# A change to a kernel

A Trainium2 kernel in raw Bass. Each change is traced through the code before it is run; then its result is given, and at the end why.

## The inputs

From the reference program:

~~~python
D_MODEL = 1024
BATCH = 1
SEQ = 512
DEPTH = 1
N_META = 16
D_SSD = D_MODEL
D_CONF = D_MODEL
D_MIX = D_SSD + D_CONF
SSD_HEADDIM = 64
SSD_HEADS = D_SSD // SSD_HEADDIM
SSD_GROUPS = 4
SSD_HPG = SSD_HEADS // SSD_GROUPS
SSD_STATE = 128
SSD_CONV = 4
SSD_CHUNK = 128
D_XBC = D_SSD + 2 * SSD_GROUPS * SSD_STATE
CONF_KERNEL = 31
D_IN = D_SSD + D_XBC + SSD_HEADS + 2 * D_CONF
PEER_HEADS = 8
PEER_NKEYS = 128
PEER_EXPERTS = PEER_NKEYS * PEER_NKEYS
PEER_DKEY = 256
PEER_TOPK = 16
PEER_BLOCK = 256
EPS = 1e-5
HEAD_DIM = 64
N_Q_HEADS = 8
N_KV_HEADS = 2
Q_REP = N_Q_HEADS // N_KV_HEADS
ATTN_WIDTH = N_Q_HEADS * HEAD_DIM
KV_WIDTH = N_KV_HEADS * HEAD_DIM
WINDOW = 128
ATTN_BLOCK = 128
N_GMLP_GROUPS = 8
GMLP_WIDTH = D_MODEL - ATTN_WIDTH
GMLP_GROUP_DIM = GMLP_WIDTH // N_GMLP_GROUPS
CHUNK = 128
MIX_WIDTH = ATTN_WIDTH + GMLP_WIDTH
IN_WIDTH = ATTN_WIDTH + 2 * KV_WIDTH + 2 * GMLP_WIDTH
N_EXPERTS = 32
TOP_K = 4
D_FF = D_MODEL
SWIGLU_LIMIT = 7.0
SWIGLU_ALPHA = 1.702
def setup_inputs(seed=0):
    out = dict(first_inputs(seed))
    for name, value in second_inputs(seed + 1).items():
        if name != "x":
            out[name + "_2"] = value
    return out
def setup_inputs(seed=0):
    import zlib
    import numpy as np
    out = dict(_drawn_inputs(seed))
    spreads = {}
    factors = {'ssd_conv_b': 2.778,
     'ssd_D': 10.657,
     'conf_conv_b': 3.146,
     'conf_ln_g': 2.779,
     'conf_ln_b': 5.152,
     'b_in_2': 3.62,
     'sinks_2': 49.815,
     'ln_v_g_2': 6.527,
     'ln_v_b_2': 24.121,
     'b_spatial_2': 4.153,
     'b_router_2': 4.347,
     'b_gate_2': 8.0,
     'b_up_2': 8.0,
     'b_down_2': 6.364,
     'ln2_b_2': 2.852,
     'ssd_norm_w': 2.751,
     'norm_ffn_w': 2.884,
     'b_out_2': 2.699}
    for name, (base, spread) in spreads.items():
        noise = np.random.default_rng([zlib.crc32(name.encode()), seed]).standard_normal(out[name].shape)
        drawn = base * np.exp(spread * noise) if base else spread * noise
        out[name] = __import__('jax').numpy.asarray(drawn.astype(out[name].dtype))
    for name, factor in factors.items():
        out[name] = (out[name] * factor).astype(out[name].dtype)
    return out
~~~

## The kernel

This version passes the check below. Parts that the changes do not touch are left out, as marked.

~~~python
from contextlib import ExitStack
import concourse.bass as bass
from concourse import mybir
F32 = mybir.dt.float32
F32R = mybir.dt.float32r
I32 = mybir.dt.int32
U32 = mybir.dt.uint32
BF16 = mybir.dt.bfloat16
ACT = mybir.ActivationFunctionType
ALU = mybir.AluOpType
AX = mybir.AxisListType
P = 128
D = 1024
KD = D // P
T = 512
# ... lines 16 to 28 left out
PH = 8
TOPK = 16
NK = 128
ds = bass.ds
def chained(eng, sem, start=0):
# ... lines 34 to 39 left out
class Stage:
    def __init__(self, nc, name):
        self.nc, self.name, self.ctx, self.sems = nc, name, ExitStack(), []
# ... lines 43 to 45 left out
    def __exit__(self, *a):
        if a[0] is None:
            self.nc.clear_and_free_semaphores(self.sems)
            self.nc.all_engine_barrier()
        return self.ctx.__exit__(*a)
    def sb(self, name, shape, dt=F32):
        return self.ctx.enter_context(self.nc.sbuf_tensor(f"{self.name}_{name}", shape, dt))
    def ps(self, name, shape, dt=F32):
        return self.ctx.enter_context(self.nc.psum_tensor(f"{self.name}_{name}", shape, dt))
    def sem(self, name):
        self.sems.append(self.nc.alloc_semaphore(f"{self.name}_{name}"))
        return self.sems[-1]
# ... lines 58 to 159 left out
def stage_project(nc, c, a):
# ... lines 161 to 173 left out
    RING = 4
    with Stage(nc, "proj") as s:
# ... lines 176 to 214 left out
        def pair(job):
# ... lines 216 to 219 left out
        with s.block() as block:
# ... lines 221 to 243 left out
            def _(pe):
                def project_dt():
                    pe.wait_ge(dt_low, 1)
                    pe.wait_ge(*released(DT_JOB - 4))
                    for m in range(M + 1):
                        n, at = (META, 0) if m == 0 else (P, META + (m - 1) * P)
                        out = ps[0:n, 7, 16 * m:16 * m + 16]
                        for k in range(KD):
                            hi, lo = c.u_hi[:, k, at:at + n], c.u_lo[:, k, at:at + n]
                            pe.matmul(out, hi, wdt_hi[:, k, :], start=(k == 0), stop=False)
                            pe.matmul(out, hi, wdt_lo[:, k, :], start=False, stop=False)
                            mm = pe.matmul(out, lo, wdt_hi[:, k, :], start=False, stop=(k == KD - 1))
                    mm.then_inc(dt_done, 1)
                for n in range(JOBS):
# ... lines 258 to 263 left out
                    for k in range(KD):
                        hi, lo = w_hi[:, n % RING, k, :], w_lo[:, n % RING, k, :]
                        for left, right in ((hi, c.u_hi), (hi, c.u_lo), (lo, c.u_hi)):
                            for h in range(2):
                                mm = pe.matmul(ps[:, 2 * (n % 4) + h, 0:HALF], left, right[:, k, h * HALF:(h + 1) * HALF],
                                               start=(k == 0 and left is hi and right is c.u_hi),
                                               stop=(k == KD - 1 and left is lo))
# ... lines 271 to 279 left out
            def _(act):
# ... lines 281 to 296 left out
                for n in range(JOBS):
# ... lines 298 to 304 left out
                    if kind == "a":
                        if i >= 2:
                            act.wait_ge(conv_end, i - 1)
                        act.activation(halves(gated[:, i % 2, pad:]), pair(n), ACT.Copy).then_inc(a_out, 1)
                    elif kind == "g":
                        if i >= 2:
                            act.wait_ge(g_ready, i - 1)
                        act.activation(halves(sg[:, i % 2, :]), pair(n), ACT.Sigmoid).then_inc(sig, 1)
                    elif kind == "x":
                        if i >= 4:
                            act.wait_ge(conv_out, i - 3)
                        act.activation(halves(raw[:, i % 4, CONV - 1:]), pair(n), ACT.Copy).then_inc(raw_in, 1)
# ... lines 317 to 319 left out
                    elif kind == "z":
                        act.activation(c.zT[:, i, 0:HALF - META], pair(n)[:, 0, META:HALF], ACT.Silu)
                        act.activation(c.zT[:, i, HALF - META:T], pair(n)[:, 1, :], ACT.Silu).then_inc(z_out, 1)
# ... lines 323 to 427 left out
def stage_ssd(nc, c, a):
    CH = M + 1
    with Stage(nc, "ssd") as s:
# ... lines 431 to 449 left out
        X = s.ps("X", [P, 2, 512])
        R = s.ps("R", [P, 2, 4, P])
# ... lines 452 to 471 left out
        with s.block() as block:
# ... lines 473 to 639 left out
            def _(dve):
# ... lines 641 to 663 left out
                def take_state(ch):
                    dve.wait_ge(st_done, ch + 1)
                    new = X[:].rearrange("p b (h d) -> p (b h) d", d=64)
                    if ch == 0:
                        dve.tensor_copy(state[:], new).then_inc(s_ok, 1)
# ... lines 669 to 671 left out
                    dve.tensor_tensor(state[:], state[:], new, ALU.add).then_inc(s_ok, 1)
# ... lines 673 to 739 left out
def stage_out_proj(nc, c, a, name, yT, w_dram, kt, resid, resid_scale, bias=None):
    RAW, RING = 4, 3
    with Stage(nc, name) as s:
# ... lines 743 to 753 left out
        with s.block() as block:
# ... lines 755 to 774 left out
            def _(pe):
                for q in range(pairs):
# ... lines 777 to 779 left out
                    for m in range(M):
                        for n in range(2):
                            out, cols = acc[:, m, n, :], slice(n * 512, n * 512 + 512)
                            for j in range(2):
                                k = 2 * q + j
                                hi, lo = y_hi[:, r, j, m * P:m * P + P], y_lo[:, r, j, m * P:m * P + P]
                                pe.matmul(out, hi, w_hi[:, r, j, cols], start=(k == 0), stop=False)
                                pe.matmul(out, hi, w_lo[:, r, j, cols], start=False, stop=False)
                                mm = pe.matmul(out, lo, w_hi[:, r, j, cols], start=False, stop=(k == kt - 1))
# ... lines 789 to 815 left out
def stage_token_norm(nc, c, a, name, dst, dstT=None, centre=False, norm=True, row_w=None, row_b=None, col_w=None,
                     save=None, first=None):
    src = c.h
    with Stage(nc, name) as s:
# ... lines 820 to 827 left out
        (w_in, summed, meaned, centred, squared, var, root, inv, scaled, turned, copied, saved, chain) = (
            s.sem(n) for n in ("w_in", "summed", "meaned", "centred", "squared", "var", "root", "inv", "scaled",
                               "turned", "copied", "saved", "chain"))
        n_w = 16 * sum(v is not None for v in (row_w, row_b, col_w))
        with s.block() as block:
            @block.sync
            def _(sp):
# ... lines 835 to 842 left out
                if save is not None:
                    for m in range(M):
                        sp.wait_ge(scaled, m + 1)
                        sp.dma_start(tokens(save)[:, m, :], dst[:, m, :]).then_inc(saved, 16)
                    sp.wait_ge(saved, 16 * M)
# ... lines 848 to 921 left out
TD = T - P
# ... lines 923 to 925 left out
STEPS = NK // 2
SCORED = 52
def stage_retrieve(nc, c, a):
    QT, R, H_BANKS = 4, 4, 4
# ... lines 930 to 932 left out
    order = []
# ... lines 934 to 941 left out
    with Stage(nc, "score") as s:
# ... lines 943 to 952 left out
        stash = s.sb("stash", [P, 2, G, TD])
        keysT = s.sb("keysT", [P, NQ, NK])
        S = s.sb("S", [P, 2, 4, QT, NK])
        v = s.sb("v", [P, 4 * QT, TOPK])
        iu = s.sb("iu", [P, 4 * QT, TOPK], U32)
# ... lines 958 to 960 left out
        pos = s.sb("pos", [P, PH, TOPK], U32)
        hi = s.sb("hi", [P, 2, PH, TOPK], U32)
# ... lines 963 to 970 left out
        s_ps = s.ps("s_ps", [P, 4, QT, NK])
        w_in = [s.sem(f"w_in{b}") for b in range(R)]
        stashed = [s.sem(f"stashed{b}") for b in range(2)]
        w_h, w_l, done, taken = (s.sem(n) for n in ("w_h", "w_l", "done", "taken"))
# ... lines 975 to 984 left out
        with s.block() as block:
            @block.sync
            def _(sp):
# ... lines 988 to 990 left out
                def save(g):
                    sp.wait_ge(taken, early_index(G * g + G - 1) + 1)
# ... lines 993 to 998 left out
                saved = 0
                for i in range(R, TILES):
                    sp.wait_ge(w_l, i - R + 1)
                    load(i)
                    if saved < GROUPS_OF and early_index(G * saved + G - 1) + R + 1 <= i:
                        save(saved)
                        saved += 1
                for g in range(saved, GROUPS_OF):
# ... lines 1007 to 1016 left out
            def _(pe):
# ... lines 1018 to 1026 left out
                def product(i):
# ... lines 1028 to 1031 left out
                    if i >= H_BANKS:
                        pe.wait_ge(taken, i - H_BANKS + 1)
# ... lines 1034 to 1039 left out
                def scores(u, i):
                    pe.wait_ge(taken, i - AFTER + 1)
# ... lines 1042 to 1064 left out
            def _(act):
# ... lines 1066 to 1083 left out
                def evict(i):
                    kind, n = order[i]
                    act.wait_ge(done, i + 1)
                    if kind == "q":
                        if n >= QT:
                            act.wait_ge(s_done, 4 * (n // QT))
                        act.activation(q[:, n % QT, :], H[:, i % H_BANKS, :], ACT.Copy).then_inc(taken, 1)
                    else:
# ... lines 1092 to 1094 left out
                        act.activation(stash[:, g % 2, n % G, :], H[:, i % H_BANKS, 0:TD], ACT.Gelu).then_inc(taken, 1)
# ... lines 1096 to 1118 left out
            def _(dve):
# ... lines 1120 to 1169 left out
                for u in range(UNITS):
# ... lines 1171 to 1187 left out
                    dve.tensor_scalar(hi[:, 0, :, :], pos[:], 4, None, ALU.logical_shift_right)
                    step(dve.tensor_scalar(hi[:, 1, :, :], pos[:], 2, None, ALU.logical_shift_right))
                    dve.tensor_copy(posf[:, 0:2, :, :], hi[:])
# ... lines 1191 to 1194 left out
                    step(dve.tensor_scalar(posf[:, 0, :, :], row, float(THIN), float(WIDE * (TOPK - THIN)), ALU.mult, ALU.add))
                    step(dve.scalar_tensor_tensor(out=posf[:, 1, :, :], in0=row, scalar=float(TOPK), in1=posf[:, 0, :, :],
                                                  op0=ALU.mult, op1=ALU.min))
                    step(dve.tensor_tensor(col, posf[:, 2, :, :], posf[:, 1, :, :], ALU.subtract))
                    for half in range(2):
                        step(dve.tensor_tensor(eq[:], place[:, half, :, :].rearrange("p k h -> p (k h)").unsqueeze(1)
                                               .to_broadcast([P, TOPK, PAIRS]), ladder[:], ALU.is_equal))
                        eq4 = eq[:].rearrange("p i (k h) -> p i k h", h=PH)
                        step(dve.tensor_tensor(eq4, eq4, fi[:, half, :, :].unsqueeze(2).to_broadcast([P, TOPK, TOPK, PH]), ALU.mult))
                        n = TOPK // 2
                        while n > 1:
                            step(dve.tensor_tensor(eq[:, 0:n, :], eq[:, 0:n, :], eq[:, n:2 * n, :], ALU.add))
                            n //= 2
                        a0, a1 = (eq[:, i, :].rearrange("p (k m h) -> p k m h", m=M, h=2) for i in range(2))
                        step(dve.tensor_tensor(by_token(half, u), a0, a1, ALU.add))
                share(UNITS - 1)
                dve.wait_ge(picks, UNITS)
                step(dve.scalar_tensor_tensor(out=c.pair_id[:], in0=pick[:, 0, 0, :], scalar=float(NK), in1=pick[:, 1, 0, :],
                                              op0=ALU.mult, op1=ALU.add))
                step(dve.tensor_copy(c.pair_gate[:], pick[:, 2, 0, :]))
TB = 64
BATCHES = TD // TB
def stage_gate_matrix(nc, c, a):
    U = 4
    R = 4
    assert SCORED + 2 * BATCHES == STEPS and 2 * 3 * KD == 4 * (TB // U - R)
    with Stage(nc, "gates") as s:
        hot = s.sb("hot", [P, R, 2, U, NK])
        out = s.sb("out", [P, 2, NK, TB])
        ps = s.ps("ps", [P, R, U, NK])
        minus = s.sb("minus", [P, TD])
        far = s.sb("far", [P, 2, NK])
        (weighed, g_done, taken, negated, spread, tented) = (s.sem(n) for n in (
            "weighed", "g_done", "taken", "negated", "spread", "tented"))
        saved = [s.sem(f"saved{b}") for b in range(2)]
        ahead = s.sem("ahead")
        per = TB // (R * U)
        late = c.hT[:].rearrange("p k t -> p (k t)").rearrange("p (j n) -> p j n", j=4)
        wd = late[:, 2:4, :]
        wd_hi, wd_lo = (s.sb(f"wd_{n}", [P, 2, D], F32R) for n in ("hi", "lo"))
        stash = s.sb("stash", [P, 2, TD])
        H = s.ps("H", [P, 2, 512])
        wd_in = [s.sem(f"wd_in{v}") for v in range(2)]
        stashed = [s.sem(f"stashed{v}") for v in range(2)]
# ... lines 1239 to 1244 stand in the diff
                shape = [P, U, NK]
                dve.tensor_scalar(minus[:], c.idxT[:, 2, :], -1.0, None, ALU.mult).then_inc(negated, 1)
                with dve.Fori(0, TD // (R * U)) as it:
                    for u in range(R):
                        at = dve.snap(it * (R * U) + u * U)
                        dve.wait_ge(g_done, it * R + (u + 1))
                        dve.tensor_tensor(hot[:, u, 1, :, :], c.count[:].unsqueeze(1).to_broadcast(shape),
                                          c.idxT[:, 1, ds(at, U)].unsqueeze(2).to_broadcast(shape), ALU.is_equal)
                        for j in range(U - 1):
                            mark = dve.tensor_scalar(hot[:, u, 0, j, :], c.count[:], c.idxT[:, 0, ds(at + j, 1)],
                                                     c.idxT[:, 2, ds(at + j, 1)], ALU.is_equal, ALU.mult)
                        mark.then_inc(weighed, 1)
            @block.gpsimd
            def _(pool):
                with pool.Fori(0, BATCHES) as b:
                    for v in range(2):
                        pool.wait_ge(wd_h, b * 2 + (v + 1))
                        pool.wait_ge(gelued, b * 2 + (v + 1))
                        pool.tensor_tensor(wd_lo[:, v, :], wd[:, v, :], wd_hi[:, v, :].bitcast(F32),
                                           ALU.subtract).then_inc(wd_l, 1)
            @block.tensor
            def _(pe):
                pe.sem_inc(g_done, R)
                with pe.Fori(0, BATCHES) as b:
                    for i in range(per):
                        for u in range(R):
                            n = b * (per * R) + (i * R + u)
                            pe.wait_ge(weighed, n + 1)
                            pe.wait_ge(tented, n + 1)
                            pe.wait_ge(taken, n + 1)
                            for j in range(U):
                                mm = pe.matmul(ps[:, u, j, :], hot[:, u, 1, j, :], hot[:, u, 0, j, :], start=True, stop=True)
                            mm.then_inc(g_done, 1)
                            if i == 0:
                                continue
                            for q in range(4 * (R * (i - 1) + u), 4 * (R * (i - 1) + u) + 4):
                                v, k, kind = q // (3 * KD), q // 3 % KD, q % 3
                                if q % (3 * KD) == 0:
                                    pe.wait_ge(wd_l, b * 2 + (v + 1))
                                    pe.wait_ge(gelued, b * 2 + (v + 1))
                                left = (wd_lo if kind == 2 else wd_hi)[:, v, k * P:k * P + P]
                                right = (c.x_lo if kind == 1 else c.x_hi)[:, k, P:T]
                                mm = pe.matmul(H[:, v, 0:TD], left, right, start=(k == 0 and kind == 0),
                                               stop=(q % (3 * KD) == 3 * KD - 1))
# ... lines 1289 to 1291 left out
            def _(act):
                def early(t):
                    act.wait_ge(h_done, t + 1)
                    if t >= 2:
                        act.wait_ge(stashed[t % 2], 16 * (t // 2))
                    act.activation(stash[:, t % 2, :], H[:, t % 2, 0:TD], ACT.Gelu).then_inc(gelued, 1)
                def split(t):
                    act.wait_ge(wd_in[t % 2], 16 * (t // 2 + 1))
                    act.activation(wd_hi[:, t % 2, :], wd[:, t % 2, :], ACT.Copy).then_inc(wd_h, 1)
                def distance(n, u, first=False):
                    if not first:
                        act.wait_ge(tented, n - 1)
                    act.activation(far[:, u % 2, :], c.count[:], ACT.Abs, scale=-1.0,
                                   bias=c.idxT[:, 0, ds(n * U + (U - 1), 1)]).then_inc(spread, 1)
                def tent(n, u):
                    at = n * U + (U - 1)
                    act.wait_ge(spread, n + 1)
                    act.activation(hot[:, u % R, 0, U - 1, :], far[:, u % 2, :], ACT.Relu, scale=minus[:, ds(at, 1)],
                                   bias=c.idxT[:, 2, ds(at, 1)]).then_inc(tented, 1)
                def take(b, q, left=None):
                    for u in range(R):
                        n = q * R + (R * per * b + u)
                        act.wait_ge(g_done, n + (R + 1))
                        act.activation(out[:, b % 2, :, ds(q * (R * U) + u * U, U)],
                                       ps[:, u, :, :].rearrange("p t i -> p i t"), ACT.Copy).then_inc(taken, 1)
                        if left is None or u + R + 1 < left:
                            distance(n + (R + 1), u + 1)
                        if left is None or u + R < left:
                            tent(n + R, u)
                act.sem_inc(taken, R)
                act.sem_inc(gelued, 2)
                act.wait_ge(negated, 1)
                distance(0, 0, first=True)
                for n in range(R):
                    distance(n + 1, n + 1, first=(n == 0))
                    tent(n, n)
                for b in range(BATCHES):
                    if b >= 1:
                        early(2 * b - 2)
                    split(2 * b)
                    if b >= 2:
                        act.wait_ge(saved[b % 2], 16 * (b // 2))
                    take(b, 0)
                    if b >= 1:
                        early(2 * b - 1)
                    split(2 * b + 1)
                    if b < BATCHES - 1:
                        with act.Fori(1, per) as q:
                            take(b, q)
# ... lines 1341 to 1346 stand in the diff
            def _(sp):
                def load(t):
                    sp.dma_start(wd[:, t % 2, :], wd_d[SCORED + t]).then_inc(wd_in[t % 2], 16)
                def save(t):
                    sp.wait_ge(gelued, t + 3)
                    sp.dma_start(c.early[SCORED + t], stash[:, t % 2, :]).then_inc(stashed[t % 2], 16)
                load(0)
                load(1)
                sp.dma_start(c.hid[:], c.early[0:4].rearrange("j p t -> p j t")).then_inc(ahead, 16)
                for i in range(2):
                    sp.dma_start(c.wu[:, i, :, :], wu_d[2 * P * i:2 * P * i + 2 * P, D:2 * D].rearrange("(e p) n -> p e n", e=2)).then_inc(ahead, 16)
                    sp.dma_start(late[:, i, :], wd_d[STEPS + i]).then_inc(ahead, 16)
                for b in range(BATCHES):
                    if b >= 1:
                        save(2 * b - 2)
                        save(2 * b - 1)
                    if b + 1 < BATCHES:
                        for v in range(2):
# ... lines 1365 to 1375 stand in the diff
    U = 8
    wd_d = a["peer_wdT"]
    wu_d = a["peer_pairs"]
    g_d = c.gates.rearrange("b p (i t) -> p b i t", t=TB)
# ... lines 1380 to 1400 stand in the diff
             "y_done", "slotted", "dotted", "pair_bent", "parted", "added", "paced", "chain"))
        with s.block() as block:
            @block.sync
            def _(sp):
                def load_gt(g, v):
                    sp.dma_start(gt[:, v, :, :].rearrange("p b (i t) -> p b i t", t=TB),
                                 g_d[:, :, ds(g * 4, 4), :]).then_inc(gt_in[v], 16)
                def ahead(it, g, u, tail=0):
                    if tail <= 4:
                        sp.wait_ge(wd_l, it + 1)
                        sp.dma_start(wd[:, u % 4, :], wd_d[ds(it + (STEPS + 4), 1), :, :].rearrange("o p n -> p (o n)")).then_inc(wd_in[u % 4], 16)
                        sp.wait_ge(hid_l, it + 1)
                        sp.dma_start(hid[:, u % 4, :], c.early[ds(it + 4, 1), :, :].rearrange("o p t -> p (o t)")).then_inc(hid_in[u % 4], 16)
                    if tail <= 6:
                        sp.wait_ge(wu_l, it * 2 + 2)
                        sp.dma_start(wu[:, u % 2, :, :], wu_d[ds(it * (2 * P) + 4 * P, 2 * P), D:2 * D].rearrange("(e p) n -> p e n", e=2)).then_inc(wu_in[u % 2], 16)
                    if tail <= 4 and u % 2 == 1:
                        sp.wait_ge(weighed, it + 1)
                        load_gt(g, u // 2 % 2)
                for i in range(4):
                    if i < 2:
# ... lines 1422 to 1431 stand in the diff
                for u in range(U):
                    ahead(STEPS - U + u, (STEPS - U) // 2 + 2 + u // 2, u, tail=u + 1)
# ... lines 1434 to 1439 stand in the diff
                    pool.sem_inc(paced, 1)
                    pool.tensor_copy(slot[:, n:n + 1], c.pair_id[:, ds(it * 2 + e, 1)]).then_inc(slotted, 1)
                    pool.wait_ge(slotted, it * 2 + (e + 1))
                    pool.sem_inc(paced, 1)
                    pool.indirect_dma_start(out=pair[:, v, :], out_offset=None, in_=a["peer_pairs"][:, :],
                                            in_offset=bass.IndirectOffsetOnAxis(ap=slot[:, n:n + 1], axis=0),
                                            bounds_check=NK * NK - 1, oob_is_err=False).then_inc(paired[v], 16)
                with pool.Fori(0, STEPS // U) as r:
                    for u in range(U):
                        it = r * U + u
                        for e in range(2):
                            gather(it, r, u, e)
            @block.tensor
            def _(pe):
                def late(it, u):
                    for k in range(KD):
                        hi, lo = wd_hi[:, u % 2, k * P:k * P + P], wd_lo[:, u % 2, k * P:k * P + P]
                        out = H[:, u % 2, 0:TD]
                        pe.matmul(out, hi, c.x_hi[:, k, P:T], start=(k == 0), stop=False)
                        pe.matmul(out, hi, c.x_lo[:, k, P:T], start=False, stop=False)
                        mm = pe.matmul(out, lo, c.x_hi[:, k, P:T], start=False, stop=(k == KD - 1))
                    mm.then_inc(h_done, 1)
                def up(e, u, hi, lo, first, last):
                    for y in range(6):
                        m, w = y // 2, slice(y % 2 * 512, y % 2 * 512 + 512)
                        h, l = hi[:, u % 2, m * P:m * P + P], lo[:, u % 2, m * P:m * P + P]
                        pe.matmul(Y[:, y, :], h, wu_hi[:, u % 2, e, w], start=first, stop=False)
                        pe.matmul(Y[:, y, :], h, wu_lo[:, u % 2, e, w], start=False, stop=False)
                        mm = pe.matmul(Y[:, y, :], l, wu_hi[:, u % 2, e, w], start=False, stop=last)
                    mm.then_inc(y_done, 1)
                def turn(it, u, first=False, last=False):
                    if not last:
                        pe.wait_ge(wd_l, it + 2)
                        if not first:
                            pe.wait_ge(gelued, it)
                        late(it + 1, u + 1)
                    pe.wait_ge(wu_l, it * 2 + 1)
                    pe.wait_ge(hid_l, it + 1)
                    up(0, u, hid_hi, hid_lo, first, False)
                    pe.wait_ge(wu_l, it * 2 + 2)
                    pe.wait_ge(new_l, it + 1)
                    up(1, u, new_hi, new_lo, False, last)
                pe.wait_ge(wd_l, 1)
                late(0, 0)
                for u in range(U):
# ... lines 1485 to 1491 left out
            def _(act):
                def split_wd(nth, n, u):
# ... lines 1494 to 1496 left out
                    act.activation(wd_hi[:, u % 2, :], wd[:, u % 4, :], ACT.Copy).then_inc(wd_h, 1)
# ... lines 1498 to 1502 left out
                def split_hid(n, u):
                    act.wait_ge(gated, n)
                    act.activation(hid_hi[:, u % 2, :], hid[:, u % 4, :], ACT.Copy).then_inc(hid_h, 1)
                def bend(n, u):
                    act.wait_ge(h_done, n)
                    act.activation(new[:, u % 2, :], H[:, u % 2, 0:TD], ACT.Gelu).then_inc(gelued, 1)
                def split_new(n, u):
                    act.wait_ge(weighed, n)
                    act.activation(new_hi[:, u % 2, :], new[:, u % 2, :], ACT.Copy).then_inc(new_h, 1)
# ... lines 1512 to 1543 left out
            def _(dve):
                step = chained(dve, chain)
                def weigh(n, u, nth_hid, nth_gt):
                    dve.wait_ge(hid_in[u % 4], nth_hid)
                    dve.wait_ge(gt_in[u // 2 % 2], nth_gt)
                    h = hid[:, u % 4, :].rearrange("p (b t) -> p b t", b=BATCHES)
                    i = 2 * (u % 2)
                    dve.tensor_tensor(h, h, gt[:, u // 2 % 2, :, i * TB:i * TB + TB], ALU.mult).then_inc(gated, 1)
                def weigh_new(n, u):
                    dve.wait_ge(gelued, n)
                    h = new[:, u % 2, :].rearrange("p (b t) -> p b t", b=BATCHES)
                    i = 2 * (u % 2) + 1
                    dve.tensor_tensor(h, h, gt[:, u // 2 % 2, :, i * TB:i * TB + TB], ALU.mult).then_inc(weighed, 1)
                def low_wd(n, u):
                    dve.wait_ge(wd_h, n)
                    dve.tensor_tensor(wd_lo[:, u % 2, :], wd[:, u % 4, :], wd_hi[:, u % 2, :].bitcast(F32), ALU.subtract).then_inc(wd_l, 1)
# ... lines 1560 to 1562 left out
                def low_hid(n, u):
                    dve.wait_ge(hid_h, n)
                    dve.tensor_tensor(hid_lo[:, u % 2, :], hid[:, u % 4, :], hid_hi[:, u % 2, :].bitcast(F32), ALU.subtract).then_inc(hid_l, 1)
                def low_new(n, u):
                    dve.wait_ge(new_h, n)
                    dve.tensor_tensor(new_lo[:, u % 2, :], new[:, u % 2, :], new_hi[:, u % 2, :].bitcast(F32), ALU.subtract).then_inc(new_l, 1)
                def project(nth, u, e):
                    v = (2 * u + e) % 4
                    dve.wait_ge(paired[v], nth)
                    d = pair[:, v, 0:D]
# ... lines 1573 to 1577 left out
                def add(n, u, e):
# ... lines 1579 to 1582 left out
                    dve.scalar_tensor_tensor(out=out, in0=pair[:, (2 * u + e) % 4, D:2 * D], scalar=part[:, u % 2, e:e + 1],
# ... lines 1584 to 1642 left out
def stage_project2(nc, c, a):
    WIDE, RAWS, RING = 256, 4, 2
    ORDER = ("gate", "gate", "kv", "q", "q", "u", "u")
    with Stage(nc, "proj2") as s:
        x_hi, x_lo = (s.sb(f"x_{n}", [P, KD, T], F32R) for n in ("hi", "lo"))
        w = s.sb("w", [P, RAWS, KD, WIDE])
        w_hi, w_lo = (s.sb(f"w_{n}", [P, RING, KD, WIDE], F32R) for n in ("hi", "lo"))
# ... lines 1650 to 1657 left out
        (cb_in, rb_in, x_high, x_low, w_high, w_low, v_done, g_done, c_done, taken, added, gelued, chain, root,
         var) = (s.sem(n) for n in ("cb_in", "rb_in", "x_high", "x_low", "w_high", "w_low", "v_done", "g_done",
                                    "c_done", "taken", "added", "gelued", "chain", "root", "var"))
        chans = ([(c.kT[:], 4)] + [(c.qT[:, j, :], j) for j in range(AJ)]
                 + [(c.uT2[:, j, :], 6 + j) for j in range(4)])
        with s.block() as block:
# ... lines 1664 to 1677 left out
            def _(pe):
# ... lines 1679 to 1683 left out
                def channel(n, i, at):
                    if i >= 3:
                        pe.wait_ge(taken, i - 2)
# ... lines 1687 to 1715 left out
            def _(act):
# ... lines 1717 to 1724 left out
                def take(i):
                    out, t = chans[i]
                    act.wait_ge(c_done, i + 1)
                    act.activation(out, ps[:, 5 + i % 3, :], ACT.Identity if i < 5 else ACT.Gelu_apprx_tanh,
                                   bias=cb[:, t:t + 1]).then_inc(taken, 1)
# ... lines 1730 to 1789 left out
def stage_attention(nc, c, a):
    W2 = 2 * P
    UNITS = M * AJ // 2
    with Stage(nc, "attn") as s:
# ... lines 1794 to 1800 left out
        S = s.ps("S", [P, 2, 4, W2])
        X = s.ps("X", [P, 2, 4, P])
# ... lines 1803 to 1811 left out
        with s.block() as block:
# ... lines 1813 to 1832 left out
            def _(pe):
                def scores(i):
                    n, j0 = unit(i)
                    lo, width = span(n)
                    if i >= 2:
                        pe.wait_ge(s_read, i - 1)
                    for r in range(4):
                        h = slice(64 * (r // 2), 64 * (r // 2) + 64)
                        mm = pe.matmul(S[:, i % 2, r, lo:lo + width], c.qT[h, j0 + r % 2, n * P:n * P + P],
                                       c.kT[h, (n - 1) * P + lo:(n - 1) * P + lo + width], start=True, stop=True)
# ... lines 1843 to 1886 left out
            def _(act):
                def exps(i):
                    lo, width = span(i // 2)
                    b = i % 2
                    act.wait_ge(maxed, i + 1)
                    for r in range(4):
                        act.activation(sc[:, b, r, lo:lo + width], sc[:, b, r, lo:lo + width], ACT.Exp,
# ... lines 1894 to 1917 left out
            def _(dve):
                step = chained(dve, chain)
                def maxes(i):
                    n, j0 = unit(i)
                    b = i % 2
                    lo, width = span(n)
# ... lines 1924 to 1926 left out
                    x = sc[:, b, :, lo:lo + width]
                    dve.scalar_tensor_tensor(out=x, in0=S[:, b, :, lo:lo + width], scalar=64 ** -0.5,
                                             in1=mask[:, lo:lo + width].unsqueeze(1).to_broadcast([P, 4, width]),
# ... lines 1930 to 1938 left out
                def norms(i):
                    b = i % 2
                    lo, width = span(i // 2)
# ... lines 1942 to 1944 left out
                    for r in range(4):
                        ins = dve.tensor_scalar(sc[:, b, r, lo:lo + width], sc[:, b, r, lo:lo + width],
# ... lines 1947 to 1972 left out
def stage_route(nc, c, a):
    ME = [P, M, EXPERTS]
    with Stage(nc, "route") as s:
# ... lines 1976 to 1980 left out
        i8 = s.sb("i8", [P, M, 8], U32)
# ... lines 1982 to 1989 left out
        over = s.sb("over", ME)
# ... lines 1991 to 1998 left out
        desti = s.sb("desti", [P, M * EK], U32)
# ... lines 2000 to 2148 left out
def stage_experts(nc, c, a):
    HT = 4
    CHUNKS, PIECES = 6, 12
    RING = 4
    PIECE = KD * CHUNK // 2
    STARTED = 2 * RAW
    with Stage(nc, "moe") as s:
        raw = c.raw
        s.sems += c.ahead
# ... lines 2158 to 2161 left out
        slot = s.sb("slot", [P, 2, 4], I32)
# ... lines 2163 to 2169 left out
        hid_hi = s.sb("hid_hi", [P, KD, P], F32R)
        hid_lo = s.sb("hid_lo", [P, KD, P], F32R)
# ... lines 2172 to 2174 left out
        X = s.ps("X", [P, 2, 4, P])
# ... lines 2176 to 2195 left out
        with s.block() as block:
# ... lines 2197 to 2225 left out
            def _(pool):
# ... lines 2227 to 2230 left out
                def gather(j, b):
                    pool.tensor_copy(slot[:, b, :], c.slots[:, ds(j, 1), :].rearrange("p o w -> p (o w)")).then_inc(slotted, 1)
                    pool.wait_ge(slotted, j + 1)
                    pool.sem_inc(paced, 1)
                    pool.indirect_dma_start(out=xg[:, b, :], out_offset=None, in_=c.h_rows[:, :],
                                            in_offset=bass.IndirectOffsetOnAxis(ap=slot[:, b, 0:1].bitcast(U32), axis=0),
# ... lines 2237 to 2239 left out
                def block_of(it, u):
                    j = it * 2 + u
                    with pool.If(j < n):
# ... lines 2243 to 2246 left out
                        pool.indirect_dma_start(out=c.pair_rows[:, :],
                                                out_offset=bass.IndirectOffsetOnAxis(ap=slot[:, u, 1:2].bitcast(U32), axis=0),
# ... lines 2249 to 2257 left out
            def _(pe):
# ... lines 2259 to 2272 left out
                def block_of(it, u):
                    j = it * 2 + u
                    with pe.If(j < n):
                        pe.wait_ge(x_low, j + 1)
                        pe.wait_ge(picked, j + 1)
                        for p in range(PIECES):
                            q, second = p // 2, p % 2
                            hi, lo = chunk_view(w_hi[p % RING][:], q), chunk_view(w_lo[p % RING][:], q)
# ... lines 2281 to 2286 left out
                            if q < 4:
# ... lines 2288 to 2291 left out
                                for k in range(4):
                                    kx = 4 * second + k
                                    pe.matmul(out, x_hi[:, kx, :], hi[:, k, :], start=False, stop=False)
                                    pe.matmul(out, x_hi[:, kx, :], lo[:, k, :], start=False, stop=False)
                                    mm = pe.matmul(out, x_lo[:, kx, :], hi[:, k, :], start=False, stop=(kx == KD - 1))
                            else:
                                for f in range(2):
# ... lines 2299 to 2301 left out
                                    for b in range(2):
                                        cols = slice(b * CHUNK, (b + 1) * CHUNK)
                                        pe.matmul(Y[:, b, :], hid_hi[:, h, :], hi[:, f, cols], start=(h == 0), stop=False)
                                        pe.matmul(Y[:, b, :], hid_hi[:, h, :], lo[:, f, cols], start=False, stop=False)
                                        mm = pe.matmul(Y[:, b, :], hid_lo[:, h, :], hi[:, f, cols], start=False, stop=(h == KD - 1))
# ... lines 2307 to 2317 left out
            def _(act):
# ... lines 2319 to 2333 left out
                def hidden(j, half):
                    act.wait_ge(turned, j * 2 + (half + 1))
                    act.activation(h_split(hid_hi, half), h_turned(half), ACT.Copy).then_inc(h_high, 1)
# ... lines 2337 to 2343 left out
                def block_of(it, u):
                    j = it * 2 + u
                    with act.If(j < n):
# ... lines 2347 to 2363 left out
                        for b in range(2):
                            ins = act.activation(y[:, u, b * CHUNK:(b + 1) * CHUNK], Y[:, b, :], ACT.Copy,
                                                 scale=slot[:, u, 2:3].bitcast(F32))
# ... lines 2367 to 2372 left out
            def _(dve):
# ... lines 2374 to 2398 left out
                def hidden(j, half):
                    dve.wait_ge(h_high, j * 2 + (half + 1))
                    dve.tensor_tensor(h_split(hid_lo, half), h_turned(half), h_split(hid_hi, half).bitcast(F32),
# ... lines 2402 to 2438 left out
def stage_combine_norm(nc, c, a, out):
    with Stage(nc, "comb") as s:
# ... lines 2441 to 2451 left out
        (gain_in, spread, gain_ok, chain, added, folded, ready, summed, centred, squared, var, root, finished, saved) = (
            s.sem(n) for n in ("gain_in", "spread", "gain_ok", "chain", "added", "folded", "ready", "summed", "centred",
                               "squared", "var", "root", "finished", "saved"))
# ... lines 2455 to 2457 left out
        with s.block() as block:
            @block.sync
            def _(sp):
# ... lines 2461 to 2465 left out
                for m in range(M):
                    sp.wait_ge(finished, m + 1)
                    sp.dma_start(tokens(out)[:, m, :], result(m)).then_inc(saved, 16)
                sp.wait_ge(saved, 16 * M)
# ... lines 2470 to 2533 left out
def program(nc, a, out):
    with ExitStack() as ctx:
# ... lines 2536 to 2542 left out
                with ExitStack() as tmp:
                    c.u_hi = c.sb(tmp, "u_hi", [P, KD, TA], F32R)
                    c.u_lo = c.sb(tmp, "u_lo", [P, KD, TA], F32R)
                    stage_norm_in(nc, c, a)
                    stage_project(nc, c, a)
                stage_ssd(nc, c, a)
            stage_out_proj(nc, c, a, "out1", c.yT, a["w_out"][0], 2 * KD, a["x"][0], 1.0)
        with ExitStack() as peer:
            c.peer(peer)
            c.split(peer)
            stage_retrieve(nc, c, a)
            c.wu = c.sb(peer, "wu", [P, 2, 2, D])
            c.hid = c.sb(peer, "hid", [P, 4, TD])
            stage_gate_matrix(nc, c, a)
            stage_peer_experts(nc, c, a)
        stage_token_norm(nc, c, a, "nfin", c.h, c.hT, row_w=a["norm_final_w"])
        second_block(nc, c, a, out)
def second_block(nc, c, a, out):
    with ExitStack() as mix:
        c.second(mix)
        stage_project2(nc, c, a)
        stage_attention(nc, c, a)
        stage_out_proj(nc, c, a, "out2", c.mixT, a["w_out_2"], KD, None, ALPHA, bias=a["b_out_2"])
    with ExitStack() as moe:
        c.routed(moe)
        stage_token_norm(nc, c, a, "ln1", c.h, c.hT, centre=True, row_w=a["ln1_g_2"], row_b=a["ln1_b_2"], save=c.h_rows)
        stage_route(nc, c, a)
        stage_experts(nc, c, a)
        stage_combine_norm(nc, c, a, out[0])
class Common:
    def __init__(self, nc, ctx):
        self.nc = nc
        self.ident = self.sb(ctx, "ident", [P, P])
        self.ones = self.sb(ctx, "ones", [P, P])
        self.upper = self.sb(ctx, "upper", [P, P])
        self.count = self.sb(ctx, "count", [P, P])
        self.count_i = self.sb(ctx, "count_i", [P, P], I32)
    def sb(self, ctx, name, shape, dt=F32):
        return ctx.enter_context(self.nc.sbuf_tensor(f"all_{name}", shape, dt))
    def stream(self, ctx):
        self.h = self.sb(ctx, "h", [P, M, D])
        self.hT = self.sb(ctx, "hT", [P, KD, T])
    def peer(self, ctx):
        self.idxT = self.sb(ctx, "idxT", [P, 3, TD])
        self.x_first = self.sb(ctx, "x_first", [P, D])
# ... lines 2588 to 2593 stand in the diff
        self.x_lo = self.sb(ctx, "x_lo", [P, KD, T], F32R)
    def second(self, ctx):
        self.qT = self.sb(ctx, "qT", [P, AJ, T])
        self.kT = self.sb(ctx, "kT", [P, T])
        self.uT2 = self.sb(ctx, "uT2", [P, 4, T])
        self.vtok = self.sb(ctx, "vtok", [P, M, P])
        self.gtok = self.sb(ctx, "gtok", [P, M, 512])
        self.mixT = self.sb(ctx, "mixT", [P, KD, T])
    def routed(self, ctx):
        self.ahead = [self.nc.alloc_semaphore(f"ahead{q}") for q in range(AHEAD)]
        self.raw = ([self.sb(ctx, f"raw{i}", [P, KD * CHUNK])[:] for i in range(RAW - 1)]
                    + [self.hT[:].rearrange("p k t -> p (k t)")])
        self.slots = self.sb(ctx, "slots", [P, NBLK + 1, 4], I32)
        self.owner = self.sb(ctx, "owner", [1, NBLK + 1], I32)
        self.table = self.nc.dram_tensor("slot_table", [P * NBLK, 4], I32, kind="Internal").ap()
        self.h_rows = self.nc.dram_tensor("h_rows", [T, D], F32, kind="Internal").ap()
        self.pair_rows = self.nc.dram_tensor("pair_rows", [ROWS, D], F32, kind="Internal").ap()
    def front(self, ctx):
        self.xbcT = self.sb(ctx, "xbcT", [P, 16, TA])
        self.zT = self.sb(ctx, "zT", [P, KD, T])
        self.dt = self.sb(ctx, "dt", [P, M + 1, HEADS])
        self.dta = self.sb(ctx, "dta", [P, M + 1, HEADS])
FRONT = ("x", "meta_tokens", "norm_mix_w", "w_in", "ssd_dt_bias", "conf_taps", "conf_conv_b", "ssd_taps",
         "ssd_conv_b", "ssd_A_log", "ssd_D", "ssd_norm_w", "conf_ln_g", "conf_ln_b")
def layout(inputs):
    import numpy as np
    v = {k: np.asarray(x) for k, x in inputs.items()}
    def channels(x):
        return np.ascontiguousarray(x.reshape(-1, P).T)
    def channel_rows(x):
        return np.ascontiguousarray(x.reshape(x.shape[0], -1, P).transpose(2, 1, 0))
    out = {k: v[k] for k in ("x", "meta_tokens", "w_in", "ssd_dt_bias", "ssd_A_log")}
    for k in ("norm_mix_w", "conf_conv_b", "ssd_conv_b", "ssd_norm_w", "conf_ln_g", "conf_ln_b"):
        out[k] = channels(v[k][0])
    out["conf_taps"] = channel_rows(v["conf_conv_w"][0])
    out["ssd_taps"] = channel_rows(v["ssd_conv_w"][0])
    diag = np.zeros((P, CK, P), np.float32)
    diag[np.arange(P), :, np.arange(P)] = out["conf_taps"][:, KD - 1, :]
    out["conf_diag"] = diag
    out["ssd_D"] = channels(np.repeat(v["ssd_D"][0], 64))
    keys = np.stack([v["peer_sub_keys_1"][0], v["peer_sub_keys_2"][0]], 1)
    out["peer_keysT"] = np.ascontiguousarray(keys.reshape(2 * PH, NK, P).transpose(2, 0, 1))
    out["w_out"] = v["w_out"]
    out["peer_w_query"] = np.ascontiguousarray(v["peer_w_query"][0].reshape(KD, P, NQ, P).transpose(2, 1, 0, 3)
                                               .reshape(NQ, P, D))
    out["peer_pairs"] = np.concatenate([v["peer_w_down"][0], v["peer_w_up"][0]], 1)
    down = v["peer_w_down"][0].reshape(NK, P, KD, P).transpose(0, 3, 2, 1).reshape(NK, P, D)
# ... lines 2641 to 2678 left out
~~~

## The check

Each version is built for the chip and then run in the instruction-level simulator with its race detector on. The run must end, and the outputs must be finite and agree with the reference within bounds. A version can fail by a data race, a semaphore race, a deadlock, NaN or inf, wrong values, a read of memory that it has not written, or a refusal by the build. The simulator fills memory that was never written with NaN and refuses most reads of bytes that still belong to an earlier tile. The race detector takes semaphore waits and drains, with what follows from them, as order. Queue order serves between TensorE's matmuls and transposes, except in the row-tile case below; on another engine it does not order a compute instruction's write after an earlier compute instruction's read, whatever the distance. It also counts as data races, when nothing orders them, two engines on one PSUM bank and 32-partition quadrant, reads included; two matmuls from different row tiles of one tiling mode into one bank and quadrant; and two Pool instructions in which different Q7 cores both read or both write the same 16 partitions, the cores being counted from each operand's start partition. A wait on an engine's compute instruction covers its earlier compute instructions. Most reads of SBUF or PSUM bytes last written under another tensor's name are refused, padding included.

## Change 1, to the kernel above

~~~diff
--- before.py
+++ after.py
@@ -1239,6 +1239,10 @@
         wd_h, wd_l, h_done, gelued = (s.sem(n) for n in ("wd_h", "wd_l", "h_done", "gelued"))
         wd_d = a["peer_wdT"]
         wu_d = a["peer_pairs"]
+        def piece_in(i):
+            return out[:, (BATCHES - 1) % 2, i * NK // 4:(i + 1) * NK // 4, :].rearrange("p i t -> p (i t)")
+        def piece_out(i):
+            return c.gates[BATCHES - 1][:, i * (NK // 4) * TB:(i + 1) * (NK // 4) * TB]
         with s.block() as block:
             @block.vector
             def _(dve):
@@ -1341,6 +1345,9 @@
                     else:
                         for q in range(1, per):
                             take(b, q, R * (per - q))
+                act.wait_ge(taken, R * per * BATCHES + R)
+                for i in range(1, 4):
+                    act.dma_start(piece_out(i), piece_in(i)).then_inc(c.tail[1], 16)
                 early(2 * BATCHES - 2)
                 early(2 * BATCHES - 1)
             @block.sync
@@ -1365,11 +1372,14 @@
                             sp.wait_ge(wd_l, 2 * b + v + 1)
                             load(2 * b + v + 2)
                     sp.wait_ge(taken, R * per * (b + 1) + R)
-                    sp.dma_start(c.gates[b], out[:, b % 2, :, :].rearrange("p i t -> p (i t)")).then_inc(saved[b % 2], 16)
+                    if b + 1 < BATCHES:
+                        sp.dma_start(c.gates[b], out[:, b % 2, :, :].rearrange("p i t -> p (i t)")).then_inc(saved[b % 2], 16)
+                    else:
+                        sp.dma_start(piece_out(0), piece_in(0)).then_inc(c.tail[0], 16)
                 save(2 * BATCHES - 2)
                 save(2 * BATCHES - 1)
                 for b in range(2):
-                    sp.wait_ge(saved[b], 16 * (BATCHES // 2))
+                    sp.wait_ge(saved[b], 16 * ((BATCHES - b) // 2))
                     sp.wait_ge(stashed[b], 16 * BATCHES)
                 sp.wait_ge(ahead, 16 * 5)
 def stage_peer_experts(nc, c, a):
@@ -1380,21 +1390,24 @@
     with Stage(nc, "experts") as s:
         wd = c.hT[:].rearrange("p k t -> p (k t)").rearrange("p (j n) -> p j n", j=4)
         wu, hid = c.wu, c.hid
-        wd_hi, wd_lo = (s.sb(f"wd_{n}", [P, 2, D], F32R) for n in ("hi", "lo"))
         wu_hi, wu_lo = (s.sb(f"wu_{n}", [P, 2, 2, D], F32R) for n in ("hi", "lo"))
-        hid_hi, hid_lo = (s.sb(f"hid_{n}", [P, 2, TD], F32R) for n in ("hi", "lo"))
-        new = s.sb("new", [P, 2, TD])
-        new_hi, new_lo = (s.sb(f"new_{n}", [P, 2, TD], F32R) for n in ("hi", "lo"))
         gt = s.sb("gt", [P, 2, BATCHES, 4 * TB])
-        pair = s.sb("pair", [P, 4, 2 * D])
-        slot = s.sb("slot", [P, 2 * U], U32)
         dot = s.sb("dot", [P, 2, 2])
         bent = s.sb("bent", [P, 2, 2])
         part = s.sb("part", [P, 2, 2])
+        slot = s.sb("slot", [P, 2 * U], U32)
+        lead = s.sb("lead", [P, D - 28 - 2 * TD])
+        hid_hi = s.sb("hid_hi", [P, 2, TD], F32R)
+        pair = s.sb("pair", [P, 4, 2 * D])
+        wd_hi, wd_lo = (s.sb(f"wd_{n}", [P, 2, D], F32R) for n in ("hi", "lo"))
+        hid_lo = s.sb("hid_lo", [P, 2, TD], F32R)
+        new = s.sb("new", [P, 2, TD])
+        new_hi, new_lo = (s.sb(f"new_{n}", [P, 2, TD], F32R) for n in ("hi", "lo"))
         Y = s.ps("Y", [P, 6, 512])
         H = s.ps("H", [P, 2, 512])
         wd_in, hid_in, paired = ([s.sem(f"{n}{i}") for i in range(4)] for n in ("wd_in", "hid_in", "paired"))
         wu_in, gt_in = ([s.sem(f"{n}{i}") for i in range(2)] for n in ("wu_in", "gt_in"))
+        s.sems += c.tail
         (wd_h, wd_l, wu_h, wu_l, hid_h, hid_l, new_h, new_l, h_done, gelued, gated, weighed, y_done, slotted, dotted,
          pair_bent, parted, added, paced, chain) = (s.sem(n) for n in (
              "wd_h", "wd_l", "wu_h", "wu_l", "hid_h", "hid_l", "new_h", "new_l", "h_done", "gelued", "gated", "weighed",
@@ -1422,10 +1435,12 @@
                         sp.sem_inc(wd_in[i], 16)
                         sp.sem_inc(wu_in[i], 16)
                     sp.sem_inc(hid_in[i], 16)
+                sp.wait_ge(c.tail[0], 16)
                 load_gt(0, 0)
                 for i in range(2, 4):
                     sp.dma_start(wd[:, i, :], wd_d[STEPS + i]).then_inc(wd_in[i], 16)
                 load_gt(1, 1)
+                sp.wait_ge(c.tail[1], 48)
                 with sp.Fori(0, STEPS // U - 1) as r:
                     for u in range(U):
                         ahead(sp.snap(r * U + u), sp.snap(r * (U // 2) + (2 + u // 2)), u)
@@ -1434,6 +1449,7 @@
             @block.gpsimd
             def _(pool):
                 pool.sem_inc(added, 4)
+                pool.wait_ge(c.tail[1], 48)
                 def gather(it, r, u, e):
                     n, v = 2 * u + e, (2 * u + e) % 4
                     pool.wait_ge(added, it * 2 + (e + 1))
@@ -2588,6 +2604,7 @@
         self.pair_id = self.sb(ctx, "pair_id", [P, PAIRS], U32)
         self.pair_gate = self.sb(ctx, "pair_gate", [P, PAIRS])
         self.early = self.nc.dram_tensor("peer_early", [STEPS, P, TD], F32, kind="Internal").ap()
+        self.tail = [self.nc.alloc_semaphore(f"gate_tail{i}") for i in range(2)]
         self.gates = self.nc.dram_tensor("peer_gates", [BATCHES, NK, NK * TB], F32, kind="Internal").ap()
     def split(self, ctx):
         self.x_hi = self.sb(ctx, "x_hi", [P, KD, T], F32R)
~~~

### Trace

1. The diff, hunk by hunk.
- Gates, helpers: `piece_in(i)` is a quarter of `out[:, 1]`; `piece_out(i)` is the matching columns of `c.gates[5]`.
- Gates, ACT: a wait on `taken`, then three DMAs of pieces 1 to 3 on `c.tail[1]`, before the last two `early` calls.
- Gates, SP: batch 5 now stores only piece 0, on `c.tail[0]`; the final `saved[1]` wait shrinks.
- Experts, allocation: the order changes, `lead` is new, and `s.sems += c.tail`.
- Experts, SP: a wait on `c.tail[0]` before `load_gt(0, 0)`, and on `c.tail[1]` before the loop.
- Experts, Pool: a wait for `c.tail[1]` at 48.
- `Common.peer`: two semaphores are allocated.

2. Constants. TD = 384, TB = 64, BATCHES = 6, R = U = 4, per = 4. The last batch is b = 5, in `out[:, 1]`. Each piece is 32 × 64 = 2048 words per partition. `piece_out(i)` covers columns 2048·i to 2048·i + 2047 of 8192. Shapes agree at [128, 2048], and the four pieces cover the batch.

3. Does ACT read finished data? `act.wait_ge(taken, R * per * BATCHES + R)` asks for 4·4·6 + 4 = 100. `act.sem_inc(taken, R)` gives 4 and the takes give 96, one for each activation. All precede the wait, so it is met and orders the writes before the reads. SP still waits at 4·4·6 + 4 = 100 too. A DMA from ACT is HWDGE, SBUF to DRAM, with no cast, so it is legal.

4. Can the ACT block stall? `early(10)` needs `h_done` at 11 and `stashed[0]` at 80. Even t = 0 to 8 is five saves, 80; `save(8)` is issued by SP at the head of b = 5 after `gelued` 11, which is 2 initial plus `early(0)` to `early(8)`. PE does not need anything that ACT does after the new wait. No cycle arises.

5. The `saved` counts. `saved[0]` gets b = 0, 2, 4, thus 48, and the wait is 16·(6//2) = 48. `saved[1]` gets b = 1, 3, thus 32, and the wait is 16·(5//2) = 32. ACT before `take(5, 0)` waits `saved[1]` at 32. These match. It also follows that the four tail stores, all of `out[:, 1]`, may be in flight when the gates stage ends: no line in it waits on `c.tail`.

6. What lies over `out[:, 1]` in the next stage? The base is the same, since `c.wu` and `c.hid` are made before both stages. Gates, in words: `hot` 0 to 4096; `out` 4096 to 20480, its second half from 12288. Pieces start at 12288, 14336, 16384 and 18432. Experts: `wu_hi` and `wu_lo` to 8192; `gt` to 11264; `dot`, `bent`, `part` to 11276; `slot` to 11292; `lead` is 1024 − 28 − 768 = 228, to 11520; `hid_hi` to 12288; `pair` 12288 to 20480; `wd_hi` from 20480. So `pair[:, v]` is exactly piece v, if packing adds no padding. With small padding `hid_hi` would reach piece 0, but its writer waits `gated`, hence `gt_in[0]`, whose load follows the `tail[0]` wait. The main overlap stays `pair` either way.

7. The rest of the experts layout. `wu_hi`, `wu_lo` and `gt` lie over `hot` and `out[:, 0]`, whose last store, b = 4, is covered by `saved[0]` at 48. `wd_hi` and what follows lie over `minus`, `far`, the weights and `stash`; `stashed` is waited at 96 for each slot, six saves each. Those are closed.

8. Space. Experts: 8192 + 3072 + 28 + 228 + 768 + 8192 + 4096 + 768 + 768 + 1536 = 27648 words. Around it: five 128-word constants 640, `h` and `hT` 8192, `idxT` 1152, `x_first` 1024, `pair_id` and `pair_gate` 256, `x_hi` and `x_lo` 8192, `wu` 4096, `hid` 1536, together 25088. The sum is 52736 words, 210944 bytes. The Trainium skill's SBUF page leaves 224 − 16, about 208 KiB, so about 1,900 bytes remain. The growth is 912 bytes. Lines 2536 to 2542 are left out and could hold more; the printed lines fit.

9. DRAM order of the gates. `load_gt(0, 0)` reads rows i = 0 to 3 of all batches and `load_gt(1, 1)` rows 4 to 7; both lie in piece 0 (i below 32), and `sp.wait_ge(c.tail[0], 16)` precedes them. Later loads follow `sp.wait_ge(c.tail[1], 48)`. The counts are 16 for one store and 48 for exactly three, so neither threshold can be met early. Nothing reads an unfinished gate.

10. Are the gathers ordered after the reads of `out`? Pool waits `c.tail[1]` at 48, which covers pieces 1, 2 and 3, hence `pair` slots 1 to 3. The first gather has it = 0, u = 0, e = 0, v = 0: `added` is already 4, `slotted` reaches 1 from Pool's own copy, then `pair[:, 0, :]` is written. Those bytes are piece 0, read by SP's DMA on `c.tail[0]`. Pool has no wait on `c.tail[0]`. SP does wait on it, but Pool waits on nothing that SP signals after that.

11. Does anything else imply piece 0 is done? ACT's DMAs come after `taken`, independent of SP's store. The stage exit clears semaphores and runs an engine barrier; SP reaches it after issuing piece 0, and a DMA outlives its issue. SP does issue `save(10)` and `save(11)` behind piece 0 and waits on `stashed`. Both shapes use 128 partitions, thus 16 engines, and the skill's DMA page says the increment lands after every earlier write of that SDMA engine, so on silicon piece 0 is probably finished by then. The same page, though, says completion is not FIFO per issuing engine, and names a DMA's own completion semaphore as the ordering a kernel author has. The check takes only semaphore waits and drains as order, and no wait on piece 0's semaphore precedes the gather. Lines 58 to 159, with the stage's block, are left out; a plain engine drain there would not cover this DMA of SP's. The pair (piece 0 read, gather write) stays unordered.

12. Semaphore lifetime. `c.tail` is not in the gates stage's list, so it is not cleared there; the experts stage clears it after its waits and its barrier. No semaphore race appears.

13. Weighing. Counts, DRAM order, layout and deadlock all close. What remains is the first gather into `pair[:, 0, :]` against the store of piece 0 from the same bytes, ordered by no wait on `c.tail[0]`. A data race is forecast; the doubt is whether the later waited saves on SP's queue are taken as covering the store.

Verdict before the run: it fails with a data race (chance of passing: 30 in 100).

### Result

The version passed the check. It also gave the right result on a Trainium2 chip.

## Why change 1 passed

A near version failed with a data race:

~~~text
RaceCondition: Single-core race (core 0)
WRITE(experts_gt) without proper synchronization with prior op READ(gates_out) that updates gate_tail1 to 16, but this WRITE only waited on gate_tail1 >= 0 since its last clear or decrement (209 increments before that are not counted). Both are SDMA packets (numbered per (queue, engine) ring, over the whole run, in the order their producers registered them): prior is packets on HWDGE queue of Activation (qActDynamicHW) engines 0,1,2,3,4,5,6,7,8,9,10,11,12,13,14,15 (#0 on engine 0); current is packets on HWDGE queue of SP (qSPDynamicHW) engines 0,1,2,3,4,5,6,7,8,9,10,11,12,13,14,15 (#186 on eng [cut]
[cut]
~~~

From that version to this one:

~~~diff
--- before.py
+++ after.py
@@ -1391,15 +1391,17 @@
         wd = c.hT[:].rearrange("p k t -> p (k t)").rearrange("p (j n) -> p j n", j=4)
         wu, hid = c.wu, c.hid
-        wd_hi, wd_lo = (s.sb(f"wd_{n}", [P, 2, D], F32R) for n in ("hi", "lo"))
         wu_hi, wu_lo = (s.sb(f"wu_{n}", [P, 2, 2, D], F32R) for n in ("hi", "lo"))
-        hid_hi, hid_lo = (s.sb(f"hid_{n}", [P, 2, TD], F32R) for n in ("hi", "lo"))
-        new = s.sb("new", [P, 2, TD])
-        new_hi, new_lo = (s.sb(f"new_{n}", [P, 2, TD], F32R) for n in ("hi", "lo"))
         gt = s.sb("gt", [P, 2, BATCHES, 4 * TB])
-        pair = s.sb("pair", [P, 4, 2 * D])
-        slot = s.sb("slot", [P, 2 * U], U32)
         dot = s.sb("dot", [P, 2, 2])
         bent = s.sb("bent", [P, 2, 2])
         part = s.sb("part", [P, 2, 2])
+        slot = s.sb("slot", [P, 2 * U], U32)
+        lead = s.sb("lead", [P, D - 28 - 2 * TD])
+        hid_hi = s.sb("hid_hi", [P, 2, TD], F32R)
+        pair = s.sb("pair", [P, 4, 2 * D])
+        wd_hi, wd_lo = (s.sb(f"wd_{n}", [P, 2, D], F32R) for n in ("hi", "lo"))
+        hid_lo = s.sb("hid_lo", [P, 2, TD], F32R)
+        new = s.sb("new", [P, 2, TD])
+        new_hi, new_lo = (s.sb(f"new_{n}", [P, 2, TD], F32R) for n in ("hi", "lo"))
         Y = s.ps("Y", [P, 6, 512])
         H = s.ps("H", [P, 2, 512])
@@ -1448,4 +1450,5 @@
             def _(pool):
                 pool.sem_inc(added, 4)
+                pool.wait_ge(c.tail[1], 48)
                 def gather(it, r, u, e):
                     n, v = 2 * u + e, (2 * u + e) % 4
~~~

No line of the gates stage waits on `c.tail`, so ACT's three stores may still read pieces 1 to 3 of `out[:, 1]` when it ends; piece 0 is treated below. In the new order `out[:, 1]`, words 12288 to 20480, coincides with `pair`, up to padding.

The near version placed `gt` after 16128 words, over pieces 1 to 3. `gt[:, 0]`, at 16128 to 17664, met piece 1's last 256 words. Its load waited only on `c.tail[0]`, while ACT reads piece 1 under `c.tail[1]`. The message names this pair: `experts_gt` against the read of `gates_out` that takes `gate_tail1` to 16.

The new order puts `gt` at 8192 to 11264, over `out[:, 0]`, whose last store is waited through `saved[0]` at 48. Slots 1 to 3 of `pair` are guarded by `pool.wait_ge(c.tail[1], 48)`; omitting that wait alone was not run.

Piece 0 is likely closed by SP's queue. `save(10)` and `save(11)` follow it, and SP waits for each `stashed[b]` at 96 before the stage barrier. The rule is from the Trainium skill's DMA page: on one engine's queue, a later descriptor's completion means the earlier one has finished reading, and the increment lands after that engine's earlier writes. Both DMAs span 128 partitions, so all 16 engines are covered.

The trace in hindsight. The forecast was wrong. Step 11 wrote down the closing fact, that `save(10)` and `save(11)` are issued behind piece 0 and waited through `stashed`, then dropped it. It took "not FIFO per issuing engine" as decisive, though that warning concerns a later DMA using fewer engines than the earlier one; here both use 16. It also assumed that only piece 0's own semaphore could order its read. What had to be ordered was a finished read of SBUF, and the same DMA page gives that for an earlier descriptor on the same queue. The printed `sp.wait_ge(stashed[b], 16 * BATCHES)` stands after the store, before the barrier and the first gather. Step 10's observation that Pool does not wait on `c.tail[0]` is true but does not leave the pair unordered. Step 5 had already gone too far in saying that all four tail stores may be in flight when the stage ends: the waits on `stashed` cover piece 0, and only ACT's three stay open. Step 13 inherits the error. The word sums of steps 6 and 8, the `saved` counts and the space total recount correctly.

To carry over. When a store is left in flight across a stage's end, map its source bytes onto the next stage's tensors. For each overlap look for its own semaphore wait, or a waited later DMA on the same queue that uses all of its engines.
